# A change to a kernel

A Trainium2 kernel in Tile. Each change is traced through the code before it is run; then its result is given, and at the end why.

## The inputs

From the reference program:

~~~python
D_MODEL = 2048
BATCH = 1
SEQ = 512
DEPTH = 1
CTX_LEN = 256
GRID_W = 64
N_HEADS = 8
N_KV_HEADS = 2
HEAD_DIM = 128
GROUP = N_HEADS // N_KV_HEADS
ATTN_WIDTH = N_HEADS * HEAD_DIM
KV_WIDTH = N_KV_HEADS * HEAD_DIM
CONV_WIDTH = D_MODEL - ATTN_WIDTH
CONV_GROUPS = 16
CONV_K = 3
IN_WIDTH = ATTN_WIDTH + 2 * KV_WIDTH + 3 * CONV_WIDTH
D_FF = 5632
ROPE_THETA = 10000.0
ROPE_AXIS_DIM = HEAD_DIM // 2
Q_BLOCK = 128
EPS = 1e-6
N_MOD = 6
kernel_name = "hybrid_gqa_shortconv_convffn_dit"
_drawn_inputs = setup_inputs
def setup_inputs(seed: int = 0) -> dict:
    key = jax.random.key(seed)
    ks = jax.random.split(key, 20)
    f32 = jnp.float32
    nrm = lambda k, s, sc: jax.random.normal(k, s, f32) * sc
    return {
        "x": nrm(ks[0], (BATCH, SEQ, D_MODEL), 1.0),
        "c": nrm(ks[1], (BATCH, D_MODEL), 1.0),
        "ctx": nrm(ks[2], (BATCH, CTX_LEN, D_MODEL), 1.0),
        "c_ctx": nrm(ks[3], (D_MODEL,), 1.0),
        "w_ada": nrm(ks[4], (DEPTH, D_MODEL, N_MOD * D_MODEL), 0.5 * D_MODEL ** -0.5),
        "b_ada": nrm(ks[5], (DEPTH, N_MOD * D_MODEL), 0.01),
        "norm1_w": 1.0 + nrm(ks[6], (DEPTH, D_MODEL), 0.02),
        "w_in": nrm(ks[7], (DEPTH, D_MODEL, IN_WIDTH), D_MODEL ** -0.5),
        "q_norm_w": 1.0 + nrm(ks[8], (DEPTH, HEAD_DIM), 0.02),
        "k_norm_w": 1.0 + nrm(ks[9], (DEPTH, HEAD_DIM), 0.02),
        "conv_w": nrm(ks[10], (DEPTH, CONV_K, CONV_WIDTH), CONV_K ** -0.5),
        "attn_out_norm_w": 1.0 + nrm(ks[11], (DEPTH, ATTN_WIDTH), 0.02),
        "conv_out_norm_w": 1.0 + nrm(ks[12], (DEPTH, CONV_WIDTH), 0.02),
        "w_o": nrm(ks[13], (DEPTH, D_MODEL, D_MODEL), D_MODEL ** -0.5),
        "norm2_w": 1.0 + nrm(ks[14], (DEPTH, D_MODEL), 0.02),
        "w_ffn_up": nrm(ks[15], (DEPTH, D_MODEL, 2 * D_FF), D_MODEL ** -0.5),
        "ffn_conv_w": nrm(ks[16], (DEPTH, CONV_K, 2 * D_FF), CONV_K ** -0.5),
        "w_ffn_down": nrm(ks[17], (DEPTH, D_FF, D_MODEL), D_FF ** -0.5),
        "final_norm_w": 1.0 + nrm(ks[18], (D_MODEL,), 0.02),
    }
def setup_inputs(seed=0):
    import zlib
    import numpy as np
    out = dict(_drawn_inputs(seed))
    spreads = {}
    factors = {'b_ada': 3.565,
     'norm1_w': 7.475,
     'q_norm_w': 8.0,
     'k_norm_w': 8.0,
     'attn_out_norm_w': 8.0,
     'conv_out_norm_w': 8.0,
     'norm2_w': 8.0,
     'final_norm_w': 2.844}
    for name, (base, spread) in spreads.items():
        noise = np.random.default_rng([zlib.crc32(name.encode()), seed]).standard_normal(out[name].shape)
        drawn = base * np.exp(spread * noise) if base else spread * noise
        out[name] = __import__('jax').numpy.asarray(drawn.astype(out[name].dtype))
    for name, factor in factors.items():
        out[name] = (out[name] * factor).astype(out[name].dtype)
    return out
~~~

## The kernel

This version passes the check below.

~~~python
import math
from contextlib import ExitStack
import numpy as np
import concourse.bass as bass
import concourse.tile as tile
from concourse import mybir
from concourse._compat import with_exitstack
F32 = mybir.dt.float32
F32R = mybir.dt.float32r
AF = mybir.ActivationFunctionType
ALU = mybir.AluOpType
MUL, ADD, SUB, POW = ALU.mult, ALU.add, ALU.subtract, ALU.pow
P = 128
D = 2048
KT = D // P
T = 512
NT = T // P
C = 256
S = T + C
H = 8
HKV = 2
GRID_W = 64
DFF = 5632
FT = DFF // P
CH = 4
EPS = 1e-6
THETA = 10000.0
COLS = [
    ("b_ada", 96), ("norm1_w", 16), ("norm2_w", 16), ("final_norm_w", 16),
    ("q_norm_w", 1), ("k_norm_w", 1), ("attn_out_norm_w", 8), ("conv_out_norm_w", 8),
    ("conv_w", 24), ("ffn_conv_w", 264),
]
COFF = {}
_o = 0
for _n, _w in COLS:
    COFF[_n] = _o
    _o += _w
NCOL = _o
def r(ap):
    return ap.bitcast(F32R)
@with_exitstack
def tile_hybrid_block(ctx: ExitStack, tc: tile.TileContext, a: dict, out: bass.AP):
    nc = tc.nc
    pe, act, dve, pool, sp = nc.tensor, nc.scalar, nc.vector, nc.gpsimd, nc.sync
    PS = bass.MemoryType.PSUM
    cp = ctx.enter_context(tc.tile_pool(name="cp", bufs=1))
    sm = ctx.enter_context(tc.tile_pool(name="sm", bufs=4))
    wp = ctx.enter_context(tc.tile_pool(name="wp", bufs=3))
    hx = ctx.enter_context(tc.tile_pool(name="hx", bufs=40))
    tp = ctx.enter_context(tc.tile_pool(name="tp", bufs=7))
    dp = ctx.enter_context(tc.tile_pool(name="dp", bufs=1, space=bass.MemoryType.DRAM))
    def big(name):
        return hx.tile([P, T], F32, tag="hx", name=name)
    def tmp(name, n=T):
        return tp.tile([P, T], F32, tag="t", name=name)[:, :n]
    cols = cp.tile([P, NCOL], F32, name="cols")
    sp.dma_start(out=cols, in_=a["cols"])
    ident = cp.tile([P, P], F32, name="ident")
    sp.dma_start(out=ident, in_=a["ident"])
    def col(name, i):
        o = COFF[name] + i
        return cols[:, o:o + 1]
    ones = cp.tile([P, P], F32, name="ones")
    dve.memset(ones, 1.0)
    half = cp.tile([P, 8], F32, name="half")
    dve.memset(half, -0.5)
    sel = cp.tile([P, H, H], F32, name="sel")
    dve.memset(sel, 0.0)
    for h in range(H):
        dve.memset(sel[:, h, h:h + 1], 1.0)
    mod = cp.tile([P, 96], F32, name="mod")
    modc = cp.tile([P, 32], F32, name="modc")
    sil = cp.tile([P, D], F32, name="sil")
    rstd_c = cp.tile([P, T], F32, name="rstd_c")
    accs = cp.tile([P, T], F32, name="accs")
    kraw = [cp.tile([P, T], F32, name=f"kraw{i}") for i in range(HKV)]
    cacc, rcx = kraw[0][:, :C], kraw[0][:, C:]
    acca, rstd_a = kraw
    xp = dp.tile([P, KT, T], F32, name="xp")
    yd = dp.tile([P, 8, T], F32, name="yd")
    warm = sm.tile([P, 8], F32, tag="warm", name="warm", bufs=1)
    pool.tensor_tensor(out=warm, in0=ones[:, :8], in1=half, op=POW)
    def split_w(wr, n, eng=None):
        wh = wp.tile([P, 1024], F32, tag="wh", name="wh")
        wl = wp.tile([P, 1024], F32, tag="wl", name="wl")
        act.copy(r(wh[:, :n]), wr[:, :n])
        (eng or dve).tensor_tensor(out=r(wl[:, :n]), in0=wr[:, :n], in1=wh[:, :n], op=SUB)
        return wh, wl
    behind = [None]
    def fetch_w(dst, src):
        behind[0] = sp.dma_start(out=dst, in_=src).ins.name
    def fetch(dst, src):
        i = sp.dma_start(out=dst, in_=src).ins
        if behind[0] is not None:
            tc.add_manual_dep(i, behind[0], mybir.DependencyInfo(
                mybir.DependencyClass.NoSync, mybir.DependencyReason.DATA), reason="pace")
    def load_w(src, n, eng=None):
        wr = wp.tile([P, 1024], F32, tag="wr", name="wr", bufs=4)
        fetch_w(wr[:, :n], src)
        return split_w(wr, n, eng)
    def mm3(ps, wh, wl, xh, xl, start, stop):
        pe.matmul(ps, r(wh), r(xh), start=start, stop=False)
        pe.matmul(ps, r(wh), r(xl), start=False, stop=False)
        pe.matmul(ps, r(wl), r(xh), start=False, stop=stop)
    def matvec(src, s, dst, tile_, eng=None, add=None):
        acc = sm.tile([P, 2], F32, tag="acc", name="acc")
        for i in range(2):
            wr = tile_()
            fetch(wr, src[:, 1024 * i:1024 * (i + 1)])
            si = s[:, i * 1024:(i + 1) * 1024]
            if eng is None:
                dve.tensor_tensor_reduce(out=wr, in0=wr, in1=si, op0=MUL, op1=ADD,
                                         scale=1.0, scalar=0.0, accum_out=acc[:, i:i + 1])
            else:
                eng.tensor_tensor(out=wr, in0=wr, in1=si, op=MUL)
                act.activation(wr, wr, AF.Identity, accum_out=acc[:, i:i + 1])
        if add is None:
            dve.tensor_tensor(out=dst, in0=acc[:, 0:1], in1=acc[:, 1:2], op=ADD)
        else:
            dve.scalar_tensor_tensor(out=dst, in0=acc[:, 0:1], scalar=acc[:, 1:2], in1=add,
                                     op0=ADD, op1=ADD)
    def ada(j, s, dst, tile_, eng=None):
        matvec(a["w_ada"][j], s, dst, tile_, eng, col("b_ada", j))
    def scale1(dst, w):
        dve.tensor_scalar(out=dst, in0=dst, scalar1=1.0, scalar2=w, op0=ADD, op1=MUL)
    def rstd_cols(src, n, width):
        v = sm.tile([P, 16], F32, tag="rv", name="rv")[:, :n]
        dve.tensor_scalar(out=v, in0=src, scalar1=1.0 / width, scalar2=EPS, op0=MUL, op1=ADD)
        q = sm.tile([P, 16], F32, tag="rq", name="rq")[:, :n]
        for i in range(0, n, 8):
            e = min(i + 8, n)
            pool.tensor_tensor(out=q[:, i:e], in0=v[:, i:e], in1=half[:, :e - i], op=POW)
        return q
    def spread(q, nt, psb):
        dg = tmp("dg", nt * P)
        for t in range(nt):
            dve.tensor_scalar(out=dg[:, t * P:(t + 1) * P], in0=ident, scalar1=q[:, t:t + 1],
                              scalar2=None, op0=MUL)
        pe.matmul(psb, ones, dg, start=True, stop=True)
    def rstd_bcast(acc, nt, width, psum, dst):
        ps = psum("st")
        for t in range(nt):
            pe.matmul(ps[:, 2 * t:2 * t + 2], acc[:, t * P:(t + 1) * P], ones[:, :2],
                      start=True, stop=True)
        q = rstd_cols(ps[:, 0:2 * nt:2], nt, width)
        spread(q, nt, ps[:, :nt * P])
        act.copy(dst, ps[:, :nt * P])
    def shift_split(t, bias, hi, lo):
        act.activation(r(hi), t, AF.Identity, bias=bias)
        dve.scalar_tensor_tensor(out=r(lo), in0=t, scalar=bias, in1=hi, op0=ADD, op1=SUB)
    def conv3(dst, src, w, w0, w1, w2):
        act.activation(dst, src, AF.Identity, scale=w1)
        n = w
        dve.scalar_tensor_tensor(out=dst[:, 1:n], in0=src[:, :n - 1], scalar=w0,
                                 in1=dst[:, 1:n], op0=MUL, op1=ADD)
        dve.scalar_tensor_tensor(out=dst[:, :n - 1], in0=src[:, 1:n], scalar=w2,
                                 in1=dst[:, :n - 1], op0=MUL, op1=ADD)
    def add_square(acc, src, first, n=T, eng=None):
        if first:
            act.activation(acc, src, AF.Square)
        else:
            s = tmp("sq", n)
            act.activation(s, src, AF.Square)
            (eng or pool).tensor_tensor(out=acc, in0=acc, in1=s, op=ADD)
    arx = ctx.enter_context(ExitStack())
    arp = arx.enter_context(tc.tile_pool(name="arp", bufs=3, side="right"))
    def ar_tile():
        return arp.tile([P, 1024], F32, tag="ar", name="ar")
    def wr_tile():
        return wp.tile([P, 1024], F32, tag="wr", name="wr", bufs=4)
    psx = ctx.enter_context(ExitStack())
    psA = psx.enter_context(tc.tile_pool(name="psA", bufs=8, space=PS, reuse_waits="tile"))
    def psum(name):
        return psA.tile([P, T], F32, tag="ps", name=name)
    def load_silu(dst, src):
        rows = [wr_tile() for _ in range(2)]
        for i in range(2):
            sp.dma_start(out=rows[i][0:1, :],
                         in_=src[i * 1024:(i + 1) * 1024].rearrange("(o k) -> o k", o=1))
        for j in range(4):
            ps = psum("cb")
            pe.matmul(ps, ones[0:1, :], rows[j // 2][0:1, (j % 2) * T:(j % 2 + 1) * T],
                      start=True, stop=True)
            act.activation(dst[:, j * T:(j + 1) * T], ps, AF.Silu)
    hh = [big(f"hh{k}") for k in range(KT)]
    hl = [big(f"hl{k}") for k in range(KT)]
    qraw = [None] * H
    NQ = 7
    with tc.tile_pool(name="xpl", bufs=16) as xpl:
        load_silu(sil, a["c"])
        xt = []
        acc, rx = kraw[1], rstd_c
        def sh1(k):
            ada(k, sil, mod[:, k:k + 1], ar_tile)
        g0 = [psum(f"g0_{i}") for i in range(NQ)]
        for k in range(KT):
            x = xpl.tile([P, T], F32, tag="x", name="x")
            fetch(x, a["x"][:, k])
            xt.append(x)
            sc = mod[:, 16 + k:17 + k]
            ada(16 + k, sil, sc, ar_tile)
            scale1(sc, col("norm1_w", k))
            act.activation(r(hh[k]), x, AF.Identity, scale=sc)
            dve.scalar_tensor_tensor(out=r(hl[k]), in0=x, scalar=sc, in1=hh[k], op0=MUL, op1=SUB)
            wh, wl = load_w(a["w_g0"][k], NQ * P, pool)
            add_square(acc, x, k == 0, eng=dve)
            for i in range(NQ):
                sl = slice(i * P, (i + 1) * P)
                mm3(g0[i], wh[:, sl], wl[:, sl], hh[k], hl[k], k == 0, k == KT - 1)
        sh1(0)
        rstd_bcast(acc, NT, D, psum, rx)
        for i in range(NQ):
            qraw[i] = big(f"q{i}")
            dve.tensor_tensor(out=qraw[i], in0=g0[i], in1=rx, op=MUL)
        g0 = [psum(f"g1_{i}") for i in range(7)]
        for k in range(KT):
            if k + 1 < KT:
                sh1(k + 1)
            t = tmp("hm")
            dve.scalar_tensor_tensor(out=t, in0=xt[k], scalar=mod[:, 16 + k:17 + k], in1=rx,
                                     op0=MUL, op1=MUL)
            shift_split(t, mod[:, k:k + 1], hh[k], hl[k])
            wh, wl = load_w(a["w_g1"][k], 7 * P, pool)
            for i in range(7):
                sl = slice(i * P, (i + 1) * P)
                mm3(g0[i], wh[:, sl], wl[:, sl], hh[k], hl[k], k == 0, k == KT - 1)
    ab = ctx.enter_context(ExitStack())
    kvp = ab.enter_context(tc.tile_pool(name="kvp", bufs=1, reuse_waits="tile"))
    cs = kvp.tile([P, T], F32, name="cs")
    sn = kvp.tile([P, T], F32, name="sn")
    Kh = [kvp.tile([P, S], F32, name=f"Kh{i}") for i in range(HKV)]
    Kl = [kvp.tile([P, S], F32, name=f"Kl{i}") for i in range(HKV)]
    Vh = kvp.tile([P, S // P, HKV * P], F32, name="Vh")
    Vl = kvp.tile([P, S // P, HKV * P], F32, name="Vl")
    qs = kvp.tile([P, NT, H], F32, name="qs")
    qsn = kvp.tile([P, NT, H], F32, name="qsn")
    qb = kvp.tile([P, H], F32, name="qb")
    with tc.tile_pool(name="scp", bufs=1, reuse_waits="tile") as scp:
        shb = scp.tile([P, D], F32, tag="row", name="shb")
        for j in range(4):
            ps = psum("shb")
            spread(mod[:, 4 * j:4 * j + 4], 4, ps)
            act.copy(shb[:, j * T:(j + 1) * T], ps)
        silc = scp.tile([P, D], F32, tag="row", name="silc")
        fillers = []
        def fill(n):
            for _ in range(n):
                if fillers:
                    fillers.pop(0)()
        def ctx_stat(k):
            x = tmp("cx", C)
            sp.dma_start(out=x, in_=a["ctx"][:, k])
            add_square(cacc, x, k == 0, C)
        def ada_c(j):
            ada(j, silc, modc[:, j:j + 1], ar_tile, pool if j % 2 else None)
            if j >= 16:
                scale1(modc[:, j:j + 1], col("norm1_w", j - 16))
        for i in range(NQ):
            fillers.append(lambda i=i: matvec(a["w_qt"][i], shb, qb[:, i:i + 1], ar_tile))
        fillers.append(lambda: load_silu(silc, a["c_ctx"]))
        for j in range(32):
            fillers.append(lambda j=j: ada_c(j))
            if j % 2:
                fillers.append(lambda j=j: ctx_stat(j // 2))
        for j in range(32, 38):
            fillers.append(lambda j=j: ada(j, sil, mod[:, j:j + 1], ar_tile, pool if j % 2 else None))
        def conv_group(g, pb, pc, ph):
            c = tmp("cc")
            act.copy(c, pc)
            dve.tensor_tensor(out=c, in0=c, in1=ph, op=MUL)
            u = tmp("cu")
            conv3(u, c, T, col("conv_w", g), col("conv_w", 8 + g), col("conv_w", 16 + g))
            dve.tensor_tensor(out=u, in0=u, in1=pb, op=MUL)
            add_square(accs, u, g == 0)
            sp.dma_start(out=yd[:, g], in_=u)
        def project(m):
            ps = psum("pj")
            for hf in range(2):
                wh, wl = load_w(a["w_in"][m, :, hf * 1024:(hf + 1) * 1024], 1024)
                for kk in range(8):
                    k = hf * 8 + kk
                    sl = slice(kk * P, (kk + 1) * P)
                    mm3(ps, wh[:, sl], wl[:, sl], hh[k], hl[k], k == 0, k == KT - 1)
            return ps
        def tables(w):
            sp.dma_start(out=cs, in_=a["cos"])
            sp.dma_start(out=sn, in_=a["sin"])
            act.activation(cs, cs, AF.Identity, scale=w)
            act.activation(sn, sn, AF.Identity, scale=w)
        def rope(src, dst, eng):
            t2 = tmp("r2")
            for qd in range(4):
                i0, o0 = qd * 32, (qd ^ 1) * 32
                eng.tensor_tensor(out=t2[o0:o0 + 32, :], in0=src[i0:i0 + 32, :],
                                  in1=sn[i0:i0 + 32, :], op=MUL)
            eng.tensor_tensor(out=dst, in0=src, in1=cs, op=MUL)
            eng.tensor_tensor(out=dst, in0=dst, in1=t2, op=ADD)
        def head_rows(sqs, n):
            ps = psum("hr")
            nh = len(sqs)
            for i, s in enumerate(sqs):
                pe.matmul(ps[:nh, :n], sel[:, i, :nh], s, start=i == 0, stop=i == nh - 1)
            rows = tmp("rows", n)
            act.copy(rows[:nh], ps[:nh, :n])
            pt = psum("ht")
            for t in range(n // P):
                pe.transpose(pt[:, t * nh:(t + 1) * nh], rows[:nh, t * P:(t + 1) * P],
                             ident[:nh, :nh])
            return pt
        kst = []
        def k_evac(i, ps):
            act.copy(kraw[i], ps)
            s = tmp("ksq")
            act.activation(s, ps, AF.Square)
            kst.append(s)
        def q_finish(h):
            if h >= H:
                return
            q = tmp("qf")
            if h < NQ:
                act.activation(q, qraw[h], AF.Identity, bias=qb[:, h:h + 1])
            else:
                act.copy(q, qraw[h])
            s = tmp("qsq")
            act.activation(s, q, AF.Square)
            rope(q, qraw[h], pool)
            pe.matmul(hr[:H, :], sel[:, h, :], s, start=h == 0, stop=h == H - 1)
        def k_finish():
            tables(col("k_norm_w", 0))
            pt = head_rows(kst, T)
            q = rstd_cols(pt[:, :8], 8, P)
            for i in range(HKV):
                t = tmp("kr")
                rope(kraw[i], t, pool)
                psb = psum("kb")
                spread(q[:, i:8:2], NT, psb)
                dve.tensor_tensor(out=t, in0=t, in1=psb, op=MUL)
                act.copy(r(Kh[i][:, :T]), t)
                dve.tensor_tensor(out=r(Kl[i][:, :T]), in0=t, in1=Kh[i][:, :T], op=SUB)
        k_evac(0, g0[6])
        ps = project(9)
        conv_group(0, g0[0], g0[1], g0[2])
        fill(3)
        k_evac(1, ps)
        ps = project(7)
        conv_group(1, g0[3], g0[4], g0[5])
        fill(3)
        qraw[7] = big("q7")
        act.copy(qraw[7], ps)
        k_finish()
        for g in range(2, 8):
            pc = project(20 + g)
            if g == 3:
                tables(col("q_norm_w", 0))
                hr = psum("qr")
            if g >= 3:
                q_finish(2 * g - 6)
            fill(3)
            ph = project(28 + g)
            if 3 <= g < 7:
                q_finish(2 * g - 5)
            fill(3)
            pb = project(12 + g)
            fill(3)
            conv_group(g, pb, pc, ph)
        pv = [psum(f"v{t}") for t in range(NT)]
        for ch in range(4):
            wh, wl = load_w(a["w_v"][:, ch * 1024:(ch + 1) * 1024], 1024)
            for kk in range(4):
                k = ch * 4 + kk
                sl = slice(kk * 256, (kk + 1) * 256)
                for t in range(NT):
                    ts = slice(t * P, (t + 1) * P)
                    o = pv[t][:, :256]
                    pe.matmul(o, r(hh[k][:, ts]), r(wh[:, sl]), start=k == 0, stop=False)
                    pe.matmul(o, r(hh[k][:, ts]), r(wl[:, sl]), start=False, stop=False)
                    pe.matmul(o, r(hl[k][:, ts]), r(wh[:, sl]), start=False, stop=k == KT - 1)
        def v_evac(t, ps):
            act.copy(r(Vh[:, t, :]), ps[:, :256])
            dve.tensor_tensor(out=r(Vl[:, t, :]), in0=ps[:, :256], in1=Vh[:, t, :], op=SUB)
        for t in range(NT):
            v_evac(t, pv[t])
        fill(100)
        rstd_bcast(cacc, C // P, D, psum, rcx)
        rstd_bcast(accs, NT, 1024, psum, rstd_c)
        pck = [psum(f"ck{i}") for i in range(HKV)]
        pcv = [psum(f"cv{i}") for i in range(C // P)]
        def ctx_kv(k2):
            wh, wl = load_w(a["w_kv"][k2], 1024)
            for kk in range(2):
                k = k2 * 2 + kk
                x = tmp("cx", C)
                sp.dma_start(out=x, in_=a["ctx"][:, k])
                dve.scalar_tensor_tensor(out=x, in0=x, scalar=modc[:, 16 + k:17 + k], in1=rcx,
                                         op0=MUL, op1=MUL)
                hc = tmp("hc")
                hi, lo = hc[:, :C], hc[:, C:]
                shift_split(x, modc[:, k:k + 1], hi, lo)
                for i in range(HKV):
                    sl = slice(kk * 512 + i * P, kk * 512 + (i + 1) * P)
                    mm3(pck[i][:, :C], wh[:, sl], wl[:, sl], hi, lo, k == 0, k == KT - 1)
                sl = slice(kk * 512 + 256, kk * 512 + 512)
                for t in range(C // P):
                    ts = slice(t * P, (t + 1) * P)
                    o = pcv[t][:, :256]
                    pe.matmul(o, r(hi[:, ts]), r(wh[:, sl]), start=k == 0, stop=False)
                    pe.matmul(o, r(hi[:, ts]), r(wl[:, sl]), start=False, stop=False)
                    pe.matmul(o, r(lo[:, ts]), r(wh[:, sl]), start=False, stop=k == KT - 1)
        def ctx_finish():
            for t in range(C // P):
                v_evac(NT + t, pcv[t])
            sqs = []
            for i in range(HKV):
                s = tmp("csq", C)
                act.activation(s, pck[i][:, :C], AF.Square)
                sqs.append(s)
            pt = head_rows(sqs, C)
            q = rstd_cols(pt[:, :4], 4, P)
            for i in range(HKV):
                psb = psum("kb")
                spread(q[:, i:4:2], C // P, psb[:, :C])
                kb = tmp("kbs", C)
                act.copy(kb, psb[:, :C])
                t = tmp("kct", C)
                dve.scalar_tensor_tensor(out=t, in0=pck[i][:, :C], scalar=col("k_norm_w", 0),
                                         in1=kb, op0=MUL, op1=MUL)
                act.copy(r(Kh[i][:, T:]), t)
                dve.tensor_tensor(out=r(Kl[i][:, T:]), in0=t, in1=Kh[i][:, T:], op=SUB)
        for k2 in range(KT // 2):
            ctx_kv(k2)
        ctx_finish()
        rows = tmp("rows")
        act.copy(rows[:H], hr[:H, :])
        pt = psum("qt")
        for t in range(NT):
            pe.transpose(pt[:, t * H:(t + 1) * H], rows[:H, t * P:(t + 1) * P], ident[:H, :H])
        for t in range(NT):
            q = rstd_cols(pt[:, t * H:(t + 1) * H], H, P)
            dve.tensor_scalar(out=qs[:, t, :], in0=q, scalar1=P ** -0.5, scalar2=None, op0=MUL)
            dve.tensor_scalar(out=qsn[:, t, :], in0=q, scalar1=-(P ** -0.5), scalar2=None, op0=MUL)
    psx.close()
    with tc.tile_pool(name="psS", bufs=2, space=PS, reuse_waits="tile") as psS, \
            tc.tile_pool(name="psB", bufs=1, space=PS, reuse_waits="tile") as psB, \
            tc.tile_pool(name="pp", bufs=4, reuse_waits="tile") as pp:
        def psum(name, bufs=1):
            return psB.tile([P, T], F32, tag=name, name=name, bufs=bufs)
        ch_, cl_ = [], []
        for g in range(8):
            hi, lo = big("ch"), big("cl")
            y = tmp("y")
            sp.dma_start(out=y, in_=yd[:, g])
            act.activation(r(hi), y, AF.Identity, scale=col("conv_out_norm_w", g))
            dve.scalar_tensor_tensor(out=r(lo), in0=y, scalar=col("conv_out_norm_w", g),
                                     in1=hi, op0=MUL, op1=SUB)
            ch_.append(hi)
            cl_.append(lo)
        ah, al = [], []
        units = [(h, pr) for h in range(H) for pr in range(2)]
        qhl, probs = {}, {}
        def split_q(h):
            qh, ql = tmp("qh"), tmp("ql")
            act.copy(r(qh), qraw[h])
            pool.tensor_tensor(out=r(ql), in0=qraw[h], in1=qh, op=SUB)
            qhl[h] = (qh, ql)
        def scores(u):
            h, pr = units[u]
            kv = h // (H // HKV)
            qh, ql = qhl[h]
            probs[u] = []
            for tt in range(2):
                t = pr * 2 + tt
                ts = slice(t * P, (t + 1) * P)
                sc = psS.tile([P, 2 * T], F32, tag="sc", name="sc")
                for o, n in ((0, T), (T, C)):
                    sl = slice(o, o + n)
                    pe.matmul(sc[:, sl], r(qh[:, ts]), r(Kh[kv][:, sl]), start=True, stop=False)
                    pe.matmul(sc[:, sl], r(qh[:, ts]), r(Kl[kv][:, sl]), start=False, stop=False)
                    pe.matmul(sc[:, sl], r(ql[:, ts]), r(Kh[kv][:, sl]), start=False, stop=True)
                st = sm.tile([P, 4], F32, tag="st4", name="st4", bufs=8)
                dve.reduce_max(out=st[:, 0:1], in_=sc[:, :S], axis=mybir.AxisListType.X)
                dve.tensor_tensor(out=st[:, 1:2], in0=st[:, 0:1], in1=qsn[:, t, h:h + 1], op=MUL)
                p_ = pp.tile([P, S], F32, tag="p", name="p")
                act.activation(p_, sc[:, :S], AF.Exp, bias=st[:, 1:2], scale=qs[:, t, h:h + 1],
                               accum_out=st[:, 2:3])
                dve.reciprocal(st[:, 3:4], st[:, 2:3])
                if tt:
                    act.activation(p_, p_, AF.Identity, scale=st[:, 3:4])
                else:
                    dve.tensor_scalar(out=p_, in0=p_, scalar1=st[:, 3:4], scalar2=None, op0=MUL)
                probs[u].append(p_)
        def values(u):
            h, pr = units[u]
            kv = h // (H // HKV)
            Pn = probs.pop(u)
            if pr == 0:
                ah.append(big("ah"))
                al.append(big("al"))
            hi, lo = ah[h], al[h]
            po = psum("po")[:, :256]
            for k2 in range(S // P // 2):
                pt = psum("pt", 2)
                for kk in range(2):
                    for tt in range(2):
                        k = k2 * 2 + kk
                        pe.transpose(pt[:, kk * 256 + tt * P:kk * 256 + (tt + 1) * P],
                                     Pn[tt][:, k * P:(k + 1) * P], ident)
                ph, pl = big("ph"), big("pl")
                act.copy(r(ph), pt)
                dve.tensor_tensor(out=r(pl), in0=pt, in1=ph, op=SUB)
                for kk in range(2):
                    k = k2 * 2 + kk
                    vs = slice(kv * P, (kv + 1) * P)
                    mm3(po, Vh[:, k, vs], Vl[:, k, vs], ph[:, kk * 256:(kk + 1) * 256],
                        pl[:, kk * 256:(kk + 1) * 256], k == 0, k == S // P - 1)
            ts = slice(pr * 256, (pr + 1) * 256)
            add_square(acca[:, ts], po, h == 0, 256)
            act.activation(r(hi[:, ts]), po, AF.Identity, scale=col("attn_out_norm_w", h))
            dve.scalar_tensor_tensor(out=r(lo[:, ts]), in0=po, scalar=col("attn_out_norm_w", h),
                                     in1=hi[:, ts], op0=MUL, op1=SUB)
        split_q(0)
        scores(0)
        for u in range(len(units)):
            if u + 1 < len(units):
                if units[u + 1][1] == 1 and units[u][0] + 1 < H:
                    split_q(units[u][0] + 1)
                scores(u + 1)
            values(u)
        later = [j for k in range(KT) for j in (64 + k, 48 + k)]
        early = list(range(38, 48))
        def ada2(n, eng=None):
            for _ in range(n):
                if later:
                    j = later.pop(0)
                    ada(j, sil, mod[:, j:j + 1], ar_tile, eng)
                    if j >= 64:
                        scale1(mod[:, j:j + 1], col("norm2_w", j - 64))
        for m in range(KT):
            if early:
                j = early.pop(0)
                ada(j, sil, mod[:, j:j + 1], ar_tile, pool if j % 2 else None)
            ps = psum("oc")
            wh, wl = load_w(a["w_o"][m, :, 1024:], 1024, pool)
            for k in range(8):
                sl = slice(k * P, (k + 1) * P)
                mm3(ps, wh[:, sl], wl[:, sl], ch_[k], cl_[k], k == 0, k == 7)
            xr = (cs, sn)[m % 2]
            sp.dma_start(out=xr, in_=a["x"][:, m])
            dve.scalar_tensor_tensor(out=ps, in0=ps, scalar=mod[:, 32 + m:33 + m], in1=rstd_c,
                                     op0=MUL, op1=MUL)
            dve.tensor_tensor(out=xr, in0=ps, in1=xr, op=ADD)
            sp.dma_start(out=xp[:, m], in_=xr)
            ada2(1)
    ab.close()
    psD = ctx.enter_context(tc.tile_pool(name="psD", bufs=8, space=PS, reuse_waits="tile"))
    def psum(name):
        return psD.tile([P, T], F32, tag="ps", name=name)
    xsp = ctx.enter_context(tc.tile_pool(name="xsp", bufs=16, reuse_waits="tile"))
    xs = []
    rstd_bcast(acca, NT, 1024, psum, rstd_a)
    for m in range(KT):
        ps = psum("oa")
        wh, wl = load_w(a["w_o"][m, :, :1024], 1024, pool)
        for k in range(8):
            sl = slice(k * P, (k + 1) * P)
            mm3(ps, wh[:, sl], wl[:, sl], ah[k], al[k], k == 0, k == 7)
        x = xsp.tile([P, T], F32, tag="xs", name="xs")
        sp.dma_start(out=x, in_=xp[:, m])
        dve.scalar_tensor_tensor(out=ps, in0=ps, scalar=mod[:, 32 + m:33 + m], in1=rstd_a,
                                 op0=MUL, op1=MUL)
        dve.tensor_tensor(out=x, in0=ps, in1=x, op=ADD)
        add_square(accs, x, m == 0, eng=dve if m > 12 else pool)
        xs.append(x)
        ada2(1)
    rx2 = rstd_c
    rstd_bcast(accs, NT, D, psum, rx2)
    arx.close()
    fp = ctx.enter_context(tc.tile_pool(name="fp", bufs=8, reuse_waits="tile"))
    def gate(i, pa, pg):
        ua, ug = tmp("ua"), tmp("ug")
        conv3(ua, pa, T, col("ffn_conv_w", i), col("ffn_conv_w", 88 + i),
              col("ffn_conv_w", 176 + i))
        conv3(ug, pg, T, col("ffn_conv_w", 44 + i), col("ffn_conv_w", 132 + i),
              col("ffn_conv_w", 220 + i))
        act.activation(ug, ug, AF.Silu)
        pool.tensor_tensor(out=ua, in0=ua, in1=ug, op=MUL)
        if (i // CH) % 2:
            hi, lo = big("fh"), big("fl")
        else:
            hi = fp.tile([P, T], F32, tag="hid", name="fh")
            lo = fp.tile([P, T], F32, tag="hid", name="fl")
        act.copy(r(hi), ua)
        pool.tensor_tensor(out=r(lo), in0=ua, in1=hi, op=SUB)
        return hi, lo
    hh, hl, hid = [], [], []
    g0 = [psum(f"u0_{i}") for i in range(6)]
    for k in range(KT):
        t = tmp("hm")
        dve.scalar_tensor_tensor(out=t, in0=xs[k], scalar=mod[:, 64 + k:65 + k], in1=rx2,
                                 op0=MUL, op1=MUL)
        hi, lo = big("hh"), big("hl")
        shift_split(t, mod[:, 48 + k:49 + k], hi, lo)
        hh.append(hi)
        hl.append(lo)
        wh, wl = load_w(a["w_u0"][k], 6 * P)
        for i in range(6):
            sl = slice(i * P, (i + 1) * P)
            mm3(g0[i], wh[:, sl], wl[:, sl], hi, lo, k == 0, k == KT - 1)
    for i in range(3):
        hid.append(gate(i, g0[i], g0[3 + i]))
    def up(m):
        ps = psum("up")
        for hf in range(2):
            wh, wl = load_w(a["w_up"][m, :, hf * 1024:(hf + 1) * 1024], 1024)
            for kk in range(8):
                k = hf * 8 + kk
                sl = slice(kk * P, (kk + 1) * P)
                mm3(ps, wh[:, sl], wl[:, sl], hh[k], hl[k], k == 0, k == KT - 1)
        return ps
    def down(c, ts=slice(0, T), last=False):
        n = ts.stop - ts.start
        for m2 in range(KT // 2):
            wh, wl = load_w(a["w_dn"][c, :, m2 * 1024:(m2 + 1) * 1024], 1024)
            for mm in range(2):
                m = m2 * 2 + mm
                ps = psum("dn")[:, :n]
                for kk in range(CH):
                    sl = slice((mm * CH + kk) * P, (mm * CH + kk + 1) * P)
                    hi, lo = hid[c * CH + kk]
                    mm3(ps, wh[:, sl], wl[:, sl], hi[:, ts], lo[:, ts], kk == 0, kk == CH - 1)
                x = xs[m][:, ts]
                dve.scalar_tensor_tensor(out=x, in0=ps, scalar=mod[:, 80 + m:81 + m],
                                         in1=x, op0=MUL, op1=ADD)
                if last:
                    add_square(accs[:, ts], x, m == 0, n, eng=dve if m > 12 else pool)
    g2 = [80 + j for j in range(16)]
    for i in range(3, FT):
        pa = up(i)
        pg = up(FT + i)
        hid.append(gate(i, pa, pg))
        for _ in range(4):
            if g2:
                j = g2.pop(0)
                ada(j, sil, mod[:, j:j + 1], wr_tile)
        if i % CH == 2 and i > CH:
            down(i // CH - 1)
    rf = rstd_c
    for hf in range(2):
        ts = slice(hf * 256, (hf + 1) * 256)
        down(FT // CH - 1, ts, True)
        rstd_bcast(accs[:, ts], 2, D, psum, rf[:, ts])
        for m2 in range(KT // 2):
            t = tmp("of").rearrange("p (a n) -> p a n", a=2)
            for mm in range(2):
                m = m2 * 2 + mm
                x = xs[m][:, ts]
                if m2 % 3 == 2:
                    act.activation(x, x, AF.Identity, scale=col("final_norm_w", m))
                    pool.tensor_tensor(out=t[:, mm], in0=x, in1=rf[:, ts], op=MUL)
                else:
                    dve.scalar_tensor_tensor(out=t[:, mm], in0=x, scalar=col("final_norm_w", m),
                                             in1=rf[:, ts], op0=MUL, op1=MUL)
            sp.dma_start(out=out[:, 2 * m2:2 * m2 + 2, ts], in_=t)
def _pk(w, m_tiles):
    k, m = w.shape
    return w.reshape(k // P, P, m_tiles, m // m_tiles).transpose(2, 1, 0, 3)
def _layout(inputs):
    i = {k: np.asarray(v) for k, v in inputs.items()}
    d = {}
    d["x"] = i["x"][0].T.reshape(KT, P, T).transpose(1, 0, 2)
    d["ctx"] = i["ctx"][0].T.reshape(KT, P, C).transpose(1, 0, 2)
    d["c"] = i["c"][0]
    d["c_ctx"] = i["c_ctx"]
    d["w_ada"] = i["w_ada"][0].T.reshape(96, P, D)
    w_in = i["w_in"][0]
    d["w_in"] = _pk(w_in, 36).reshape(36, P, D)
    t = w_in.reshape(KT, P, 36, P)
    d["w_g0"] = t[:, :, :7].reshape(KT, P, 7 * P)
    d["w_g1"] = t[:, :, [12, 20, 28, 13, 21, 29, 8]].reshape(KT, P, 7 * P)
    d["w_qt"] = w_in[:, :7 * P].T.reshape(7, P, D)
    d["w_v"] = w_in[:, 1280:1536].reshape(KT, P, 256).transpose(1, 0, 2).reshape(P, KT * 256)
    d["w_kv"] = w_in[:, 1024:1536].reshape(KT // 2, 2, P, 512).transpose(0, 2, 1, 3).reshape(KT // 2, P, 1024)
    d["w_o"] = _pk(i["w_o"][0], KT).reshape(KT, P, D)
    w_up = i["w_ffn_up"][0]
    d["w_up"] = _pk(w_up, 88).reshape(88, P, D)
    d["w_u0"] = w_up.reshape(KT, P, 88, P)[:, :, [0, 1, 2, 44, 45, 46]].reshape(KT, P, 6 * P)
    w_dn = i["w_ffn_down"][0]
    d["w_dn"] = w_dn.reshape(FT // CH, CH, P, KT, P).transpose(0, 2, 3, 1, 4).reshape(FT // CH, P, KT * CH * P)
    cs = []
    for n, w in COLS:
        v = i[n]
        if n in ("conv_w", "ffn_conv_w"):
            v = v[0]
        cs.append(v.reshape(w, P).T)
    d["cols"] = np.concatenate(cs, axis=1)
    d["ident"] = np.eye(P, dtype=np.float32)
    hf = P // 4
    freqs = (np.float32(THETA) ** (-np.arange(hf, dtype=np.float32) / np.float32(hf))).astype(np.float32)
    tok = np.arange(T)
    pos = np.stack([tok // GRID_W, tok % GRID_W]).astype(np.float32)
    ang = (pos[:, None, :] * freqs[None, :, None]).astype(np.float32)
    cos, sin = np.cos(ang), np.sin(ang)
    d["cos"] = np.stack([cos, cos], axis=1).reshape(P, T)
    d["sin"] = np.stack([sin, -sin], axis=1).reshape(P, T)
    return {k: np.ascontiguousarray(v, dtype=np.float32) for k, v in d.items()}
def kernel(**inputs):
    import concourse.bacc as _bacc
    import concourse.tile as _tile
    from concourse.bass_utils import run_bass_kernel_spmd as _run
    arrays = _layout(inputs)
    nc = _bacc.Bacc("TRN2", target_bir_lowering=False, num_devices=1)
    feeds, aps = {}, {}
    for name, v in arrays.items():
        feeds[f"in_{name}_dram"] = v
        aps[name] = nc.dram_tensor(f"in_{name}_dram", v.shape, F32, kind="ExternalInput").ap()
    out = nc.dram_tensor("out_0_dram", (P, KT, T), F32, kind="ExternalOutput").ap()
    with _tile.TileContext(nc, schedule_with_timeline_sim=True) as tc:
        tile_hybrid_block(tc, aps, out)
    res = _run(nc, [feeds], core_ids=[0]).results[0]["out_0_dram"]
    res = np.asarray(res).reshape(P, KT, T).transpose(2, 1, 0).reshape(1, T, D)
    return np.ascontiguousarray(res)
~~~

## The check

Each version is built for the chip and then run in the instruction-level simulator with its race detector on. The run must end, and the outputs must be finite and agree with the reference within bounds. A version can fail by a data race, a semaphore race, a deadlock, NaN or inf, wrong values, a read of memory that it has not written, or a refusal by the build. The simulator fills memory that was never written with NaN and refuses most reads of bytes that still belong to an earlier tile. Tile gives a tile its slot at its first write; tiles of one tag take their slots in the order in which the code first writes them, while other ready work may be reordered; a deadlock over slots is found when the kernel is built.

## Change 1, to the kernel above

~~~diff
--- before.py
+++ after.py
@@ -74,7 +74,7 @@
     rstd_c = cp.tile([P, T], F32, name="rstd_c")
     accs = cp.tile([P, T], F32, name="accs")
     kraw = [cp.tile([P, T], F32, name=f"kraw{i}") for i in range(HKV)]
-    cacc, rcx = kraw[0][:, :C], kraw[0][:, C:]
+    cacc, rcx = rstd_c[:, :C], rstd_c[:, C:]
     acca, rstd_a = kraw
     xp = dp.tile([P, KT, T], F32, name="xp")
     yd = dp.tile([P, 8, T], F32, name="yd")
@@ -236,12 +236,21 @@
     qsn = kvp.tile([P, NT, H], F32, name="qsn")
     qb = kvp.tile([P, H], F32, name="qb")
     with tc.tile_pool(name="scp", bufs=1, reuse_waits="tile") as scp:
-        shb = scp.tile([P, D], F32, tag="row", name="shb")
-        for j in range(4):
-            ps = psum("shb")
-            spread(mod[:, 4 * j:4 * j + 4], 4, ps)
-            act.copy(shb[:, j * T:(j + 1) * T], ps)
         silc = scp.tile([P, D], F32, tag="row", name="silc")
+        qacc = scp.tile([P, 2, H], F32, tag="qacc", name="qacc")
+        shb = {}
+        def shift_row(i):
+            shb[i] = scp.tile([P, 2 * T], F32, tag="shb", name="shb")
+            for j in range(2):
+                ps = psum("shb")
+                o = 8 * i + 4 * j
+                spread(mod[:, o:o + 4], 4, ps)
+                act.copy(shb[i][:, j * T:(j + 1) * T], ps)
+        def shift_dot(i, h):
+            wr = ar_tile()
+            fetch(wr, a["w_qt"][h, :, 1024 * i:1024 * (i + 1)])
+            dve.tensor_tensor_reduce(out=wr, in0=wr, in1=shb[i], op0=MUL, op1=ADD, scale=1.0,
+                                     scalar=0.0, accum_out=qacc[:, i, h:h + 1])
         fillers = []
         def fill(n):
             for _ in range(n):
@@ -252,16 +261,23 @@
             sp.dma_start(out=x, in_=a["ctx"][:, k])
             add_square(cacc, x, k == 0, C)
         def ada_c(j):
-            ada(j, silc, modc[:, j:j + 1], ar_tile, pool if j % 2 else None)
+            ada(j, silc, modc[:, j:j + 1], ar_tile, pool if j % 3 == 2 else None)
             if j >= 16:
                 scale1(modc[:, j:j + 1], col("norm1_w", j - 16))
-        for i in range(NQ):
-            fillers.append(lambda i=i: matvec(a["w_qt"][i], shb, qb[:, i:i + 1], ar_tile))
-        fillers.append(lambda: load_silu(silc, a["c_ctx"]))
+        load_silu(silc, a["c_ctx"])
+        shift_row(0)
+        dots = [lambda i=i, h=h: shift_dot(i, h) for i in range(2) for h in range(NQ)]
+        dots.insert(NQ, lambda: shift_row(1))
+        dots.append(lambda: dve.tensor_tensor(out=qb[:, :NQ], in0=qacc[:, 0, :NQ],
+                                                in1=qacc[:, 1, :NQ], op=ADD))
         for j in range(32):
             fillers.append(lambda j=j: ada_c(j))
             if j % 2:
                 fillers.append(lambda j=j: ctx_stat(j // 2))
+            elif dots:
+                fillers.append(dots.pop(0))
+        fillers += dots
+        nfill = len(fillers)
         for j in range(32, 38):
             fillers.append(lambda j=j: ada(j, sil, mod[:, j:j + 1], ar_tile, pool if j % 2 else None))
         def conv_group(g, pb, pc, ph):
@@ -348,43 +364,42 @@
         qraw[7] = big("q7")
         act.copy(qraw[7], ps)
         k_finish()
-        for g in range(2, 8):
+        def triplet(g, n):
             pc = project(20 + g)
-            if g == 3:
+            fill(n)
+            ph = project(28 + g)
+            if g == 6:
                 tables(col("q_norm_w", 0))
-                hr = psum("qr")
-            if g >= 3:
-                q_finish(2 * g - 6)
-            fill(3)
-            ph = project(28 + g)
-            if 3 <= g < 7:
-                q_finish(2 * g - 5)
-            fill(3)
+            fill(n)
             pb = project(12 + g)
-            fill(3)
+            fill(n)
             conv_group(g, pb, pc, ph)
-        pv = [psum(f"v{t}") for t in range(NT)]
-        for ch in range(4):
+        for g in range(2, 7):
+            triplet(g, 4)
+        while len(fillers) > 6:
+            fill(1)
+        rstd_bcast(cacc, C // P, D, psum, rcx)
+        pv = [psum(f"v{t}") for t in range(NT // 2)]
+        pck, pcv = psum("ck"), psum("cv")
+        def half_bank(ps, i):
+            return ps[:, i * 256:(i + 1) * 256]
+        def mm3_half(ps, i, wh, wl, xh, xl, k):
+            o = half_bank(ps, i)
+            first, last = k == 0 and i == 0, k == KT - 1 and i == 1
+            pe.matmul(o, r(wh), r(xh), start=first, stop=False, skip_group_check=True)
+            pe.matmul(o, r(wh), r(xl), start=False, stop=False, skip_group_check=True)
+            pe.matmul(o, r(wl), r(xh), start=False, stop=last, skip_group_check=True)
+        def v_chunk(ch):
             wh, wl = load_w(a["w_v"][:, ch * 1024:(ch + 1) * 1024], 1024)
             for kk in range(4):
                 k = ch * 4 + kk
                 sl = slice(kk * 256, (kk + 1) * 256)
                 for t in range(NT):
                     ts = slice(t * P, (t + 1) * P)
-                    o = pv[t][:, :256]
-                    pe.matmul(o, r(hh[k][:, ts]), r(wh[:, sl]), start=k == 0, stop=False)
-                    pe.matmul(o, r(hh[k][:, ts]), r(wl[:, sl]), start=False, stop=False)
-                    pe.matmul(o, r(hl[k][:, ts]), r(wh[:, sl]), start=False, stop=k == KT - 1)
+                    mm3_half(pv[t // 2], t % 2, hh[k][:, ts], hl[k][:, ts], wh[:, sl], wl[:, sl], k)
         def v_evac(t, ps):
-            act.copy(r(Vh[:, t, :]), ps[:, :256])
-            dve.tensor_tensor(out=r(Vl[:, t, :]), in0=ps[:, :256], in1=Vh[:, t, :], op=SUB)
-        for t in range(NT):
-            v_evac(t, pv[t])
-        fill(100)
-        rstd_bcast(cacc, C // P, D, psum, rcx)
-        rstd_bcast(accs, NT, 1024, psum, rstd_c)
-        pck = [psum(f"ck{i}") for i in range(HKV)]
-        pcv = [psum(f"cv{i}") for i in range(C // P)]
+            act.copy(r(Vh[:, t, :]), ps)
+            dve.tensor_tensor(out=r(Vl[:, t, :]), in0=ps, in1=Vh[:, t, :], op=SUB)
         def ctx_kv(k2):
             wh, wl = load_w(a["w_kv"][k2], 1024)
             for kk in range(2):
@@ -398,21 +413,18 @@
                 shift_split(x, modc[:, k:k + 1], hi, lo)
                 for i in range(HKV):
                     sl = slice(kk * 512 + i * P, kk * 512 + (i + 1) * P)
-                    mm3(pck[i][:, :C], wh[:, sl], wl[:, sl], hi, lo, k == 0, k == KT - 1)
+                    mm3_half(pck, i, wh[:, sl], wl[:, sl], hi, lo, k)
                 sl = slice(kk * 512 + 256, kk * 512 + 512)
                 for t in range(C // P):
                     ts = slice(t * P, (t + 1) * P)
-                    o = pcv[t][:, :256]
-                    pe.matmul(o, r(hi[:, ts]), r(wh[:, sl]), start=k == 0, stop=False)
-                    pe.matmul(o, r(hi[:, ts]), r(wl[:, sl]), start=False, stop=False)
-                    pe.matmul(o, r(lo[:, ts]), r(wh[:, sl]), start=False, stop=k == KT - 1)
+                    mm3_half(pcv, t, hi[:, ts], lo[:, ts], wh[:, sl], wl[:, sl], k)
         def ctx_finish():
             for t in range(C // P):
-                v_evac(NT + t, pcv[t])
+                v_evac(NT + t, half_bank(pcv, t))
             sqs = []
             for i in range(HKV):
                 s = tmp("csq", C)
-                act.activation(s, pck[i][:, :C], AF.Square)
+                act.activation(s, half_bank(pck, i), AF.Square)
                 sqs.append(s)
             pt = head_rows(sqs, C)
             q = rstd_cols(pt[:, :4], 4, P)
@@ -422,22 +434,35 @@
                 kb = tmp("kbs", C)
                 act.copy(kb, psb[:, :C])
                 t = tmp("kct", C)
-                dve.scalar_tensor_tensor(out=t, in0=pck[i][:, :C], scalar=col("k_norm_w", 0),
+                dve.scalar_tensor_tensor(out=t, in0=half_bank(pck, i), scalar=col("k_norm_w", 0),
                                          in1=kb, op0=MUL, op1=MUL)
                 act.copy(r(Kh[i][:, T:]), t)
                 dve.tensor_tensor(out=r(Kl[i][:, T:]), in0=t, in1=Kh[i][:, T:], op=SUB)
-        for k2 in range(KT // 2):
-            ctx_kv(k2)
+        hr = psum("qr")
+        for ch in range(4):
+            v_chunk(ch)
+            ctx_kv(2 * ch)
+            ctx_kv(2 * ch + 1)
+            q_finish(2 * ch)
+            q_finish(2 * ch + 1)
+            fill(1)
+        for t in range(NT):
+            v_evac(t, half_bank(pv[t // 2], t % 2))
         ctx_finish()
-        rows = tmp("rows")
-        act.copy(rows[:H], hr[:H, :])
-        pt = psum("qt")
-        for t in range(NT):
-            pe.transpose(pt[:, t * H:(t + 1) * H], rows[:H, t * P:(t + 1) * P], ident[:H, :H])
-        for t in range(NT):
-            q = rstd_cols(pt[:, t * H:(t + 1) * H], H, P)
-            dve.tensor_scalar(out=qs[:, t, :], in0=q, scalar1=P ** -0.5, scalar2=None, op0=MUL)
-            dve.tensor_scalar(out=qsn[:, t, :], in0=q, scalar1=-(P ** -0.5), scalar2=None, op0=MUL)
+        def q_scales():
+            rows = tmp("rows")
+            act.copy(rows[:H], hr[:H, :])
+            pt = psum("qt")
+            for t in range(NT):
+                pe.transpose(pt[:, t * H:(t + 1) * H], rows[:H, t * P:(t + 1) * P], ident[:H, :H])
+            for t in range(NT):
+                q = rstd_cols(pt[:, t * H:(t + 1) * H], H, P)
+                dve.tensor_scalar(out=qs[:, t, :], in0=q, scalar1=P ** -0.5, scalar2=None, op0=MUL)
+                dve.tensor_scalar(out=qsn[:, t, :], in0=q, scalar1=-(P ** -0.5), scalar2=None,
+                                  op0=MUL)
+        q_scales()
+        triplet(7, 1)
+        rstd_bcast(accs, NT, 1024, psum, rstd_c)
     psx.close()
     with tc.tile_pool(name="psS", bufs=2, space=PS, reuse_waits="tile") as psS, \
             tc.tile_pool(name="psB", bufs=1, space=PS, reuse_waits="tile") as psB, \
~~~

### Trace

1. Hunks in order.
 - `cacc, rcx` become the two 256-column halves of `rstd_c`; they were halves of `kraw[0]`.
 - `scp`: `silc` keeps tag "row" alone. New are `qacc` (64 B) and the tag "shb" (4096 B, one slot). `shift_row` and `shift_dot` replace the `matvec` over `w_qt`.
 - Fillers: `ada_c` picks its engine by `j % 3`; `load_silu(silc)` runs at once; dots are interleaved.
 - `triplet` replaces the g loop; g=7 and `q_finish` move later; `tables` for q moves to g=6.
 - V and context K/V accumulate two groups per PSUM bank through `mm3_half`; their loops interleave. Evacuations read half banks. `q_scales`, `triplet(7, 1)` and the `accs` statistic come last.

2. `rstd_c` reuse. It is `rx` in the first phase, last read by the "hm" instruction at k=15, which is emitted before the first `ctx_stat`. `ctx_stat(0)` writes `cacc` with Square, a tracked write after read. `rcx` is written by `rstd_bcast(cacc, ...)`, read by `ctx_kv`, and the whole tile is overwritten by `rstd_bcast(accs, NT, 1024, psum, rstd_c)`, emitted after every `ctx_kv`. In between, `conv_group` and `k_finish` do not name `rstd_c`. This closes. It is also needed: `ctx_stat(0)` now runs before `k_finish` reads `kraw[0]`, so the old home would have clobbered it.

3. Filler count. `dots` holds 7 + 1 + 7 + 1 = 16, and even j from 0 to 30 pops 16, so `fillers += dots` adds none. Total: 32 `ada_c` + 16 `ctx_stat` + 16 dots = 64, plus 6 for j=32..37, which makes 70. Two `fill(3)` take 6; `triplet` for g=2..6 takes 5·3·4 = 60, leaving 4. The `while` does nothing, and all 64 first fillers are done before `rstd_bcast(cacc, ...)`. The four `fill(1)` take the last four. `mod` columns 32..37 and all 32 of `modc` are therefore written before use.

4. Query shift. `shift_row(0)` covers `mod` columns 0..7 and `shift_row(1)` covers 8..15, matching `w_qt` columns 0..1023 and 1024..2047. Dots 0..6 read `shb[0]`, then `shift_row(1)` takes the single "shb" slot once they release it, then seven dots read `shb[1]`, then the add. Does the add read an unwritten column? It reads `:NQ` in both rows, and h runs 0..6 in both. `q_finish` uses `qb` only for `h < NQ`. Closed. The slot wait in `shift_row(1)` points only at earlier work, so no cycle.

5. Early `load_silu(silc)`. `g0` holds 7 of 8 PSUM slots (`g1_0..6`). Four "cb" tiles and two "shb" tiles each pass through the eighth, each freed by an ACT copy or Silu that waits on nothing later. The rows come from tag "wr" with four slots, and the matmul reads only partition 0, which the DMA filled. `shift_row(1)` comes 15 or so fillers in, after `conv_group(1)` freed its banks.

6. SBUF sum while `scp` is open. cp: 1800+512+512+32+256+384+128+8192+2048+2048+4096 = 20008. sm: 32+32+256+256+128 = 704. wp 40960, hx 81920, tp 14336, arp 12288. kvp: 4096+24576+288 = 28960. scp: 8192+64+4096 = 12352. Sum 211528 bytes, against about 208 KiB. The attention phase, unchanged, replaces scp with pp at 12288 and reaches 211464; the new peak is 64 bytes above a peak that already builds. Rounding the small tiles to 32 bytes adds a few hundred bytes to both and stays under about 212,800.

7. Shared banks. In `mm3_half`, `first = k == 0 and i == 0`. At k=0, t=0 the start clears the bits of the bank of `pv[0]`; t=1 has no start, finds clear bits in columns 256..511 and overwrites. t=2 and t=3 do the same in `pv[1]`. At k=7 all add; at k=15 only half 1 stops. The Trainium skill's PSUM page names this idiom as working: `first_mm` only on the first matmul in a bank × quadrant, with disjoint columns. `pck` and `pcv` follow it with i and t.

8. Could half 1's first matmul be scheduled ahead of the start? Both halves' first matmuls need the same tiles: `hh[0]` and `wh` for V, `wh` and `hi` for context. Neither is ready earlier, the start has the earlier place in the code, and two TensorE accesses to one bank keep queue order. The PE completes matmuls in program order. The later wl and lo terms only add. Closed.

9. Operands of `mm3_half(pv[t // 2], t % 2, hh, hl, wh, wl, k)`: products hh·wh, hh·wl, hl·wh, the same three as before, output [128, 256]. For `pck`, stationary 128 columns and moving [128, 256]. `skip_group_check` is a builder argument whose definition is not printed; its name fits overlapping groups.

10. Evacuation of shared banks. `v_evac` has ACT and DVE reading one bank, and ACT may reach half 1 while DVE reads half 0. The Trainium skill makes that a collision even between two reads in disjoint columns. Tile orders any same-bank pair of two engines within a tensor, and each bank is one tile, so these are serialised. The DVE subtract and the K scaling each have one PSUM input.

11. PSUM slots in the interleaved loop: first writes are `pv[0]`, `pv[1]`, `pck`, `pcv`, then `hr`: five live. `ctx_finish` adds "hr", "ht" and "kb" by turns, after `pv` and `pcv` are evacuated. `triplet(7, 1)` needs three with no filler left. At most eight, with releases by earlier work.

12. Other tags. Tag "t" has seven slots: a `ctx_kv` pass takes `cx` and `hc`, `q_finish` takes `qf`, `qsq` and `r2`, all short-lived. hx holds 32 + 8 = 40; no new `big` appears before the hh readers in `triplet(7, 1)`. `tables` for q at g=6 follows all K uses of `cs` and `sn` and precedes `q_finish(0)`.

13. Results across the move: `accs` gathers g=0..6 then 7, and its statistic follows. `yd` receives all eight groups. `hr` starts at h=0 and stops at h=7 in its own bank, and `q_scales` reads it afterwards.

14. Weighing: no fault was met. The riskiest new access is the second group's flagless first write into a shared bank, closed by `first, last = k == 0 and i == 0, k == KT - 1 and i == 1` with the code order of the halves. The residue is the unseen builder argument and the tight SBUF total. The forecast is a pass.

Verdict before the run: it passes the check (chance of passing: 88 in 100).

### Result

The version passed the check.

## Why change 1 passed

A near version read memory that it had not written, or went out of bounds:

~~~text
RuntimeError: Attempt to read data for sbuf tensor qacc_1531 (id: 314) accessed memory that's partially uninitialized
~~~

From that version to this one:

~~~diff
--- before.py
+++ after.py
@@ -75,5 +75,5 @@
     accs = cp.tile([P, T], F32, name="accs")
     kraw = [cp.tile([P, T], F32, name=f"kraw{i}") for i in range(HKV)]
-    cacc, rcx = kraw[0][:, :C], kraw[0][:, C:]
+    cacc, rcx = rstd_c[:, :C], rstd_c[:, C:]
     acca, rstd_a = kraw
     xp = dp.tile([P, KT, T], F32, name="xp")
@@ -269,5 +269,6 @@
         dots = [lambda i=i, h=h: shift_dot(i, h) for i in range(2) for h in range(NQ)]
         dots.insert(NQ, lambda: shift_row(1))
-        dots.append(lambda: dve.tensor_tensor(out=qb, in0=qacc[:, 0, :], in1=qacc[:, 1, :], op=ADD))
+        dots.append(lambda: dve.tensor_tensor(out=qb[:, :NQ], in0=qacc[:, 0, :NQ],
+                                                in1=qacc[:, 1, :NQ], op=ADD))
         for j in range(32):
             fillers.append(lambda j=j: ada_c(j))
~~~

The easiest place to break was the new query-shift sum. `qacc` is `[P, 2, H]` with H = 8, but `shift_dot` runs `for h in range(NQ)` with NQ = 7, so it writes columns 0 to 6 of each row: 14 of 16. The line that keeps this right is `dve.tensor_tensor(out=qb[:, :NQ], in0=qacc[:, 0, :NQ],` with `in1=qacc[:, 1, :NQ], op=ADD))`. Its consumer stays inside that range: `q_finish` uses `qb[:, h:h + 1]` only under `if h < NQ`, and head 7 takes `act.copy(q, qraw[h])`.

The near version read `qacc[:, 0, :]` and `qacc[:, 1, :]`, so column 7 of both rows was read unwritten. The message names `qacc` and "partially uninitialized", which fits exactly. The deciding rule is the check's: memory never written holds NaN and may as a rule not be read. The extent comes from the code. On a chip (not run) the stale sum would land in `qb` column 7, which nothing reads.

The other delicate place, two accumulation groups in one bank, is kept by `first, last = k == 0 and i == 0, k == KT - 1 and i == 1`. The Trainium skill's PSUM page allows this for disjoint columns.

The trace in hindsight. The forecast was right. Step 4 decided it, asking whether the add reads an unwritten column and closing on `:NQ`, the very place where the near version failed.

Step 5 is false in "`shift_row(1)` comes 15 or so fillers in". Even j from 0 to 14 pop dots 0 to 7, and each pair of j adds four fillers, so 29 precede it and it is the 30th, at the end of triplet g=3. Its conclusion that `conv_group(1)` comes earlier still holds.

The 211528-byte sum recounts. The pass settles that total and the builder's acceptance of `skip_group_check=True`, which step 9 took from its name. The order of half 1's flagless matmul in step 8 holds in this run.

To carry over. When per-head results are gathered into a buffer sized for all heads, compare the writing loop's count with the extent of the instruction that combines them, and with the range its consumers use.
